# Bias splitting into three bf16 parts before the MoE: division of the work between VectorE and GpSimd, and its signalling

A Trainium2 kernel in raw Bass, reviewed for correctness before it was run.

## The reference

~~~python
import jax, jax.numpy as jnp
from jax import lax
import numpy as np
D_MODEL = 1024
BATCH = 1
SEQ = 256
DEPTH = 1
DEC_BATCH = 8
DEC_SEQ = 8
PAST_LEN = 2048
PAGE_SIZE = 128
MIX_WIDTH = D_MODEL
POOL_WIDTH = MIX_WIDTH // 2
POOL_WINDOWS = (2, 4, 8, 16)
POOL_GROUPS = len(POOL_WINDOWS)
POOL_GROUP_DIM = POOL_WIDTH // POOL_GROUPS
POOL_MAX = max(POOL_WINDOWS)
DN_WIDTH = MIX_WIDTH - POOL_WIDTH
DN_HEAD_DIM = 128
DN_HEADS = DN_WIDTH // DN_HEAD_DIM
CONV_W = 4
DN_CHUNK = 64
IN_WIDTH = POOL_WIDTH + 4 * DN_WIDTH + 2 * DN_HEADS
N_EXPERTS = 32
TOP_K = 4
D_FF = D_MODEL
SWIGLU_LIMIT = 7.0
SWIGLU_ALPHA = 1.702
MOE_BLOCK = 128
PLE_DIM = 256
NORM_EPS = 1e-6
kernel_name = "hybrid_pool_gdn_moe_ple_step"
def rmsnorm(x, g):
    x32 = x.astype(jnp.float32)
    y = x32 * lax.rsqrt(jnp.mean(x32 * x32, axis=-1, keepdims=True) + NORM_EPS)
    return (y * g.astype(jnp.float32)).astype(x.dtype)
def l2norm(x):
    return x * lax.rsqrt(jnp.sum(x * x, axis=-1, keepdims=True) + NORM_EPS)
def pool_mixer(u, buf, pos0, pool_w, pool_scale):
    Bn, L, _ = u.shape
    P = POOL_MAX - 1
    ext = jnp.concatenate([buf.astype(u.dtype), u], axis=1)
    cs = jnp.cumsum(ext.astype(jnp.float32), axis=1)
    cs = jnp.concatenate([jnp.zeros((Bn, 1, POOL_WIDTH), jnp.float32), cs], axis=1)
    pos = (pos0 + jnp.arange(L)).astype(jnp.float32)
    pooled = []
    for j, w in enumerate(POOL_WINDOWS):
        sl = slice(j * POOL_GROUP_DIM, (j + 1) * POOL_GROUP_DIM)
        s = cs[:, P + 1:P + 1 + L, sl] - cs[:, P + 1 - w:P + 1 - w + L, sl]
        cnt = jnp.minimum(pos + 1.0, float(w))
        pooled.append(s / cnt[None, :, None])
    pooled = jnp.concatenate(pooled, axis=-1)
    d = (pooled - u.astype(jnp.float32)).astype(u.dtype).reshape(Bn, L, POOL_GROUPS, POOL_GROUP_DIM)
    out = jnp.einsum('blgc,gcd->blgd', d, pool_w).reshape(Bn, L, POOL_WIDTH) * pool_scale
    return out, ext[:, -P:]
def chunk_gated_delta(q, k, v, g, beta, S0):
    Bn, L, H, Dk = q.shape
    Dv = v.shape[-1]
    C = min(DN_CHUNK, L)
    n = -(-L // C)
    pad = n * C - L
    def prep(t):
        t = jnp.pad(t, [(0, 0), (0, pad)] + [(0, 0)] * (t.ndim - 2))
        t = jnp.moveaxis(t, 1, 2)
        return t.reshape(t.shape[:2] + (n, C) + t.shape[3:])
    q, k, v, g, beta = prep(q), prep(k), prep(v), prep(g), prep(beta)
    g_cum = jnp.cumsum(g, axis=-1)
    causal = jnp.tril(jnp.ones((C, C), bool))
    strict = jnp.tril(jnp.ones((C, C), bool), -1)
    diff = g_cum[..., :, None] - g_cum[..., None, :]
    decay = jnp.where(causal, jnp.exp(jnp.where(causal, diff, 0.0)), 0.0)
    k_beta = k * beta[..., None]
    M = jnp.where(strict, jnp.einsum('bhnid,bhnjd->bhnij', k_beta, k) * decay, 0.0)
    A = M + jnp.eye(C, dtype=M.dtype)
    rhs = jnp.concatenate([k_beta * jnp.exp(g_cum)[..., None], v * beta[..., None]], axis=-1)
    sol = lax.linalg.triangular_solve(A, rhs, left_side=True, lower=True)
    w_c, u_c = sol[..., :Dk], sol[..., Dk:]
    qk = jnp.einsum('bhnid,bhnjd->bhnij', q, k) * decay
    q_dec = q * jnp.exp(g_cum)[..., None]
    k_dec = k * jnp.exp(g_cum[..., -1:] - g_cum)[..., None]
    g_last = jnp.exp(g_cum[..., -1])
    xs = tuple(jnp.moveaxis(t, 2, 0) for t in (w_c, u_c, q_dec, qk, k_dec, g_last))
    def step(S, inp):
        wi, ui, qi, qki, ki, gl = inp
        v_new = ui - jnp.einsum('bhcd,bhde->bhce', wi, S)
        o = jnp.einsum('bhcd,bhde->bhce', qi, S) + jnp.einsum('bhij,bhje->bhie', qki, v_new)
        S = S * gl[..., None, None] + jnp.einsum('bhcd,bhce->bhde', ki, v_new)
        return S, o
    S, o = lax.scan(step, S0, xs)
    o = jnp.moveaxis(o, 0, 2).reshape(Bn, H, n * C, Dv)[:, :, :L]
    return jnp.moveaxis(o, 1, 2), S
def gated_deltanet(qkv, z, b, a, conv_buf, S0, conv_w, a_log, dt_bias, dn_norm):
    Bn, L, _ = qkv.shape
    ext = jnp.concatenate([conv_buf.astype(qkv.dtype), qkv], axis=1)
    acc = ext[:, 0:L] * conv_w[0]
    for j in range(1, CONV_W):
        acc = acc + ext[:, j:j + L] * conv_w[j]
    conv = jax.nn.silu(acc.astype(jnp.float32))
    new_conv = ext[:, -(CONV_W - 1):]
    q, k, v = jnp.split(conv, 3, axis=-1)
    q = l2norm(q.reshape(Bn, L, DN_HEADS, DN_HEAD_DIM)) * (DN_HEAD_DIM ** -0.5)
    k = l2norm(k.reshape(Bn, L, DN_HEADS, DN_HEAD_DIM))
    v = v.reshape(Bn, L, DN_HEADS, DN_HEAD_DIM)
    beta = jax.nn.sigmoid(b.astype(jnp.float32))
    g = -jnp.exp(a_log.astype(jnp.float32)) * jax.nn.softplus(a.astype(jnp.float32) + dt_bias.astype(jnp.float32))
    o, S = chunk_gated_delta(q, k, v, g, beta, S0.astype(jnp.float32))
    o = o * lax.rsqrt(jnp.mean(o * o, axis=-1, keepdims=True) + NORM_EPS) * dn_norm.astype(jnp.float32)
    o = o * jax.nn.silu(z.astype(jnp.float32)).reshape(Bn, L, DN_HEADS, DN_HEAD_DIM)
    return o.reshape(Bn, L, DN_WIDTH).astype(qkv.dtype), new_conv, S.astype(S0.dtype)
def moe_ffn(h, router_w, router_b, w_gate, b_gate, w_up, b_up, w_down, b_down):
    shp = h.shape
    x2d = h.reshape(-1, shp[-1])
    T = x2d.shape[0]
    logits = (x2d @ router_w + router_b).astype(jnp.float32)
    top_vals, top_idx = lax.top_k(logits, TOP_K)
    gates = jax.nn.softmax(top_vals, axis=-1).reshape(-1)
    flat_e = top_idx.reshape(-1).astype(jnp.int32)
    TK = T * TOP_K
    order = jnp.argsort(flat_e, stable=True).astype(jnp.int32)
    sorted_e = flat_e[order]
    sorted_tok = order // TOP_K
    counts = jnp.bincount(flat_e, length=N_EXPERTS).astype(jnp.int32)
    padded = (counts + MOE_BLOCK - 1) // MOE_BLOCK * MOE_BLOCK
    pad_end = jnp.cumsum(padded)
    pad_start = pad_end - padded
    start = jnp.cumsum(counts) - counts
    dest = pad_start[sorted_e] + jnp.arange(TK, dtype=jnp.int32) - start[sorted_e]
    n_blocks = -(-TK // MOE_BLOCK) + N_EXPERTS
    P = n_blocks * MOE_BLOCK
    slot_tok = jnp.full((P,), T, jnp.int32).at[dest].set(sorted_tok)
    slot_gate = jnp.zeros((P,), jnp.float32).at[dest].set(gates[order])
    block_e = jnp.minimum(jnp.searchsorted(pad_end, jnp.arange(n_blocks) * MOE_BLOCK, side='right'), N_EXPERTS - 1)
    x_pad = jnp.concatenate([x2d, jnp.zeros((1, shp[-1]), x2d.dtype)], axis=0)
    xb = x_pad[slot_tok].reshape(n_blocks, MOE_BLOCK, shp[-1])
    def expert_block(args):
        xblk, e = args
        gt = jnp.minimum(xblk @ w_gate[e] + b_gate[e], SWIGLU_LIMIT)
        up = jnp.clip(xblk @ w_up[e] + b_up[e], -SWIGLU_LIMIT, SWIGLU_LIMIT)
        hid = (up + 1.0) * (gt * jax.nn.sigmoid(SWIGLU_ALPHA * gt))
        return hid @ w_down[e] + b_down[e]
    yb = lax.map(expert_block, (xb, block_e)).reshape(P, shp[-1])
    y = jax.ops.segment_sum(yb * slot_gate[:, None].astype(yb.dtype), slot_tok, num_segments=T + 1)[:T]
    return y.reshape(shp)
def hybrid_layer(x, p, pool_buf, conv_buf, ssm0, pos0, ln_mix, w_in, pool_w, pool_scale, conv_w, a_log,
                 dt_bias, dn_norm, w_out, ln_moe, router_w, router_b, w_gate, b_gate, w_up, b_up, w_down,
                 b_down, ln_ple, w_ple_gate, w_ple):
    h = rmsnorm(x, ln_mix)
    proj = h @ w_in
    o0 = POOL_WIDTH
    o1 = o0 + 3 * DN_WIDTH
    o2 = o1 + DN_WIDTH
    o3 = o2 + DN_HEADS
    u, qkv, z, b, a = proj[..., :o0], proj[..., o0:o1], proj[..., o1:o2], proj[..., o2:o3], proj[..., o3:]
    pool_out, new_pool = pool_mixer(u, pool_buf, pos0, pool_w, pool_scale)
    dn_out, new_conv, new_ssm = gated_deltanet(qkv, z, b, a, conv_buf, ssm0, conv_w, a_log, dt_bias, dn_norm)
    x = x + jnp.concatenate([pool_out, dn_out], axis=-1) @ w_out
    x = x + moe_ffn(rmsnorm(x, ln_moe), router_w, router_b, w_gate, b_gate, w_up, b_up, w_down, b_down)
    gate = jax.nn.sigmoid((rmsnorm(x, ln_ple) @ w_ple_gate).astype(jnp.float32)).astype(x.dtype)
    x = x + (p @ w_ple) * gate
    return x, new_pool, new_conv, new_ssm
def setup_inputs(seed: int = 0) -> dict:
    key = jax.random.key(seed)
    ks = iter(jax.random.split(key, 40))
    def nrm(shape, scale):
        return jax.random.normal(next(ks), shape, jnp.float32) * scale
    dt = jnp.exp(jax.random.uniform(next(ks), (DEPTH, DN_HEADS), jnp.float32, np.log(1e-3), np.log(1e-1)))
    return {
        'x_prompt': nrm((BATCH, SEQ, D_MODEL), 1.0),
        'x_sample': nrm((DEC_BATCH, DEC_SEQ, D_MODEL), 1.0),
        'state_pool': nrm((DEPTH, DEC_BATCH, POOL_MAX - 1, POOL_WIDTH), 1.0),
        'state_conv': nrm((DEPTH, DEC_BATCH, CONV_W - 1, 3 * DN_WIDTH), 1.0),
        'state_ssm': nrm((DEPTH, DEC_BATCH, DN_HEADS, DN_HEAD_DIM, DN_HEAD_DIM), 0.1),
        'p_prompt': nrm((DEPTH, BATCH, SEQ, PLE_DIM), 1.0),
        'p_sample': nrm((DEPTH, DEC_BATCH, DEC_SEQ, PLE_DIM), 1.0),
        'ln_mix': 1.0 + nrm((DEPTH, D_MODEL), 0.02),
        'w_in': nrm((DEPTH, D_MODEL, IN_WIDTH), D_MODEL ** -0.5),
        'pool_w': nrm((DEPTH, POOL_GROUPS, POOL_GROUP_DIM, POOL_GROUP_DIM), POOL_GROUP_DIM ** -0.5),
        'pool_scale': 1.0 + nrm((DEPTH, POOL_WIDTH), 0.1),
        'conv_w': nrm((DEPTH, CONV_W, 3 * DN_WIDTH), CONV_W ** -0.5),
        'a_log': jnp.log(jax.random.uniform(next(ks), (DEPTH, DN_HEADS), jnp.float32, 1.0, 16.0)),
        'dt_bias': dt + jnp.log(-jnp.expm1(-dt)),
        'dn_norm': 1.0 + nrm((DEPTH, DN_HEAD_DIM), 0.02),
        'w_out': nrm((DEPTH, MIX_WIDTH, D_MODEL), MIX_WIDTH ** -0.5),
        'ln_moe': 1.0 + nrm((DEPTH, D_MODEL), 0.02),
        'router_w': nrm((DEPTH, D_MODEL, N_EXPERTS), D_MODEL ** -0.5),
        'router_b': nrm((DEPTH, N_EXPERTS), 0.01),
        'w_gate': nrm((DEPTH, N_EXPERTS, D_MODEL, D_FF), D_MODEL ** -0.5),
        'b_gate': nrm((DEPTH, N_EXPERTS, D_FF), 0.01),
        'w_up': nrm((DEPTH, N_EXPERTS, D_MODEL, D_FF), D_MODEL ** -0.5),
        'b_up': nrm((DEPTH, N_EXPERTS, D_FF), 0.01),
        'w_down': nrm((DEPTH, N_EXPERTS, D_FF, D_MODEL), D_FF ** -0.5),
        'b_down': nrm((DEPTH, N_EXPERTS, D_MODEL), 0.01),
        'ln_ple': 1.0 + nrm((DEPTH, D_MODEL), 0.02),
        'w_ple_gate': nrm((DEPTH, D_MODEL, D_MODEL), D_MODEL ** -0.5),
        'w_ple': nrm((DEPTH, PLE_DIM, D_MODEL), PLE_DIM ** -0.5),
        'final_norm': 1.0 + nrm((D_MODEL,), 0.02),
    }
def reference(x_prompt, x_sample, state_pool, state_conv, state_ssm, p_prompt, p_sample, ln_mix, w_in,
              pool_w, pool_scale, conv_w, a_log, dt_bias, dn_norm, w_out, ln_moe, router_w, router_b,
              w_gate, b_gate, w_up, b_up, w_down, b_down, ln_ple, w_ple_gate, w_ple, final_norm):
    hp, hs = x_prompt, x_sample
    Bp = x_prompt.shape[0]
    pool_p, conv_p, ssm_p, pool_s, conv_s, ssm_s = [], [], [], [], [], []
    for i in range(DEPTH):
        lw = (ln_mix[i], w_in[i], pool_w[i], pool_scale[i], conv_w[i], a_log[i], dt_bias[i], dn_norm[i],
              w_out[i], ln_moe[i], router_w[i], router_b[i], w_gate[i], b_gate[i], w_up[i], b_up[i],
              w_down[i], b_down[i], ln_ple[i], w_ple_gate[i], w_ple[i])
        zero_pool = jnp.zeros((Bp, POOL_MAX - 1, POOL_WIDTH), x_prompt.dtype)
        zero_conv = jnp.zeros((Bp, CONV_W - 1, 3 * DN_WIDTH), x_prompt.dtype)
        zero_ssm = jnp.zeros((Bp, DN_HEADS, DN_HEAD_DIM, DN_HEAD_DIM), state_ssm.dtype)
        hp, a1, b1, c1 = hybrid_layer(hp, p_prompt[i], zero_pool, zero_conv, zero_ssm, 0, *lw)
        hs, a2, b2, c2 = hybrid_layer(hs, p_sample[i], state_pool[i], state_conv[i], state_ssm[i], PAST_LEN, *lw)
        pool_p.append(a1)
        conv_p.append(b1)
        ssm_p.append(c1)
        pool_s.append(a2)
        conv_s.append(b2)
        ssm_s.append(c2)
    y_prompt = rmsnorm(hp, final_norm)
    y_sample = rmsnorm(hs, final_norm)
    return (y_prompt, y_sample, jnp.stack(pool_p), jnp.stack(conv_p), jnp.stack(ssm_p),
            jnp.stack(pool_s), jnp.stack(conv_s), jnp.stack(ssm_s))
_drawn_inputs = setup_inputs
def setup_inputs(seed=0):
    import zlib
    import numpy as np
    out = dict(_drawn_inputs(seed))
    spreads = {}
    factors = {'dn_norm': 2.791,
     'router_b': 2.723,
     'b_gate': 8.0,
     'b_up': 27.334,
     'b_down': 8.0,
     'ln_ple': 160.231,
     'final_norm': 20.489}
    for name, (base, spread) in spreads.items():
        noise = np.random.default_rng([zlib.crc32(name.encode()), seed]).standard_normal(out[name].shape)
        drawn = base * np.exp(spread * noise) if base else spread * noise
        out[name] = __import__('jax').numpy.asarray(drawn.astype(out[name].dtype))
    for name, factor in factors.items():
        out[name] = (out[name] * factor).astype(out[name].dtype)
    return out
~~~

## The kernel before

This version passed the check below.

Parts that the change does not touch are left out, as marked.

~~~python
from contextlib import ExitStack
import concourse.bass as bass
from concourse import mybir
F32 = mybir.dt.float32
I32 = mybir.dt.int32
BF16 = mybir.dt.bfloat16
ALU = mybir.AluOpType
ACT = mybir.ActivationFunctionType
AX_X = mybir.AxisListType.X
P = 128
D_MODEL = 1024
KT = D_MODEL // P
SEQ = 256
DB, DS = 8, 8
NSAMP = DB * DS
T = SEQ + NSAMP
TILES = [(0, P), (P, P), (SEQ, NSAMP)]
NT = len(TILES)
POOL_W = 512
WINDOWS = (2, 4, 8, 16)
PG = len(WINDOWS)
PH = max(WINDOWS) - 1
HEADS = 4
CONV = 4
CH = CONV - 1
QKV_T = 3 * HEADS
IN_W = POOL_W + 4 * HEADS * P + 2 * HEADS
NB_IN = 5
E = 32
TOPK = 4
FF = 1024
LIMIT = 7.0
ALPHA = 1.702
PLE = 256
EPS = 1e-6
CAP = 64
PAIRS = E // 2
TURNS = PAIRS // 2
MID = TURNS // 2
EPAD = E + 2
RING = 8
SLOT = 4096
CPM = 4
CPP = 3 * CPM
NCH = PAIRS * CPP
TURN = 2 * CPP
UEW = (PH + SEQ) + DB * (PH + DS)
QEW = (CH + SEQ) + DB * (CH + DS)
LEVELS = 7
OV_MAX = (T * TOPK - 1) // CAP
OV_PER = 4
OV_GROUPS = -(-OV_MAX // OV_PER)
OV_SLOTS = OV_PER * OV_GROUPS
OV_OFF = [CAP, CAP + P]
OV_CHUNKS = 6
IN_ORDER = [2, 1, 3, 0, 4]
VU = [12, 13, 14, 15, 0, 1, 2, 3]
NORMED = [4, 5, 6, 7, 0, 1, 2, 3]
ORDER = [0, 2, 1]
# ... lines 60 to 67 left out
def trunk_kernel(nc, d, o):
    with ExitStack() as ctx:
        def sb(name, shape, dt=F32):
            return ctx.enter_context(nc.sbuf_tensor(name, shape, dt))
        def sem(name):
            return ctx.enter_context(nc.semaphore(name))
        ring = sb("ring", [P, RING, SLOT])
        X = sb("x_resid", [P, NT * D_MODEL])
        H = sb("h_region", [P, QKV_T * T])
        HT = sb("ht_region", [P, KT * T])
        Q = sb("q_region", [P, QKV_T * QEW])
        U = sb("u_region", [P, PG * UEW])
        Z = sb("z_region", [P, 2 * D_MODEL])
# ... lines 81 to 99 left out
        PS = ctx.enter_context(nc.psum_tensor("ps", [P, 8, 512], F32))
# ... lines 101 to 109 left out
        VEC = {"ln_mix": 0, "ln_moe": 8, "ln_ple": 16, "pool_scale": 24, "dn_norm": 28, "conv_w": 29}
# ... lines 111 to 173 left out
        SgT = [H[:, 3072 + 384 * b:3456 + 384 * b].rearrange("p (t s) -> p t s", t=NT) for b in range(2)]
        bias3 = Z[0:3 * E, 0:1536].bitcast(BF16)
        biases = [bias3[:, m * FF:(m + 1) * FF] for m in range(3)]
        bias_f = ring[0:3 * E, 4, 0:3072]
        def rt(i):
            return Q[:, T + i * 96:T + 96 + i * 96].rearrange("p (t e) -> p t e", t=NT)
        logT = Q[0:E, 0:T]
        Lg, gtm, eqm, cum, sel, exq = (rt(i) for i in range(6))
        m8 = Q[:, 1700:1724].rearrange("p (t e) -> p t e", t=NT)
        ngt = Q[:, 1724:1727]
        den = Q[:, 1727:1730]
# ... lines 185 to 212 left out
        fnb_in = sem("fnb_in")
        out_done = sem("out_done")
        chunk_used = sem("chunk_used")
        ov_used = sem("ov_used")
        ov_filled = [sem(f"ov_filled{b}") for b in range(2)]
        ov_drained = [sem(f"ov_drained{b}") for b in range(2)]
        win_used = sem("win_used")
        filled = [sem(f"filled{b}") for b in range(8)]
        drained = [sem(f"drained{b}") for b in range(8)]
        consts = sem("consts")
        h_ready = sem("h_ready")
        ext_zero = sem("ext_zero")
        acc_ready = sem("acc_ready")
        ct_ready = sem("ct_ready")
        sq_ready = sem("sq_ready")
        norm_ready = sem("norm_ready")
        d_ready = sem("d_ready")
        v_step = sem("v_step")
        a_step = sem("a_step")
        g_step = sem("g_step")
        v_mark = sem("v_mark")
        a_mark = sem("a_mark")
        VM = {n: i + 1 for i, n in enumerate(
            ["ba", "sp_in", "g", "gcs"] + [f"diff{t}" for t in range(NT)] + [f"U{t}" for t in range(NT)]
            + ["kd", "rs0", "rs2", "rs1", "S2", "x20", "h20", "x22", "h22", "split", "x21", "h21", "m8", "sel", "gates", "S0", "ybuf_zero", "table",
               "sel_mid", "ybuf_zero_mid"] + [f"moe{t}" for t in range(NT)] + [f"h3{t}" for t in range(NT)] + [f"y{w}{t}" for t in range(NT) for w in ("", "out")])}
        AM = {n: i + 1 for i, n in enumerate(
            ["ss", "exps", "ea", "lg", "gexp"] + [f"E{t}" for t in range(NT)]
            + [f"ss2{t}" for t in ORDER] + ["exq"] + [f"ss3{t}" for t in range(NT)] + [f"ss4{t}" for t in range(NT)])}
        g_ready = sem("g_ready")
        small_zero = sem("small_zero")
        inv_ready = sem("inv_ready")
        root_ready = sem("root_ready")
        acc_pool = sem("acc_pool")
        vmasked = sem("vmasked")
        packed = sem("packed")
        poolw_in = sem("poolw_in")
        pool_stored = sem("pool_stored")
        ssm_stored = sem("ssm_stored")
        hist_stored = sem("hist_stored")
        s0_stored = sem("s0_stored")
        v_loop = sem("v_loop")
        v_ov = sem("v_ov")
        pair_sel = sem("pair_sel")
        g_act = sem("g_act")
        sig_act = sem("sig_act")
        up_act = sem("up_act")
        y_act = sem("y_act")
        ovy_act = sem("ovy_act")
        hid_act = sem("hid_act")
        ov_sel = sem("ov_sel")
        ovg_act = sem("ovg_act")
        ovs_act = sem("ovs_act")
        ovh_act = sem("ovh_act")
        uses, fills = {}, [0] * 8
        def use(name, bank):
            uses[name] = (bank, fills[bank])
            fills[bank] += 1
        rr = [0]
# ... lines 272 to 295 left out
        for s in range(1, LEVELS):
# ... lines 297 to 303 left out
            if s == 2:
                nxt("R2k")
                nxt("R2q")
        for n in ["v0", "v2", "S1", "o0", "kS1", "o2", "qS1", "v1", "oT0", "o1", "oT2", "S2",
                  "op00", "op01", "oT1", "op20", "op21", "op10", "rT00", "rT01", "rT20", "rT21", "op11",
                  "ns0a", "ns0b", "ns1a", "ns1b", "rT10", "rT11"]:
# ... lines 310 to 363 left out
        def _(sp):
# ... lines 365 to 384 left out
                             d["w_in"][0, :, b * 512:(b + 1) * 512].rearrange("(k p) c -> p k c", p=P)
                             ).then_inc(win_in[i], 16)
            sp.dma_start(wrout[:, :, :], d["router_w"][0].rearrange("(k p) e -> p k e", p=P)).then_inc(smalls_in, 16)
            sp.wait_ge(h_ready, NT)
            sp.dma_start(poolw, d["pool_w"][0].rearrange("g c e -> c g e")).then_inc(poolw_in, 16)
            is_drained(sp, "vec"), is_drained(sp, "sc"), is_drained(sp, "sp")
            sp.dma_start(s0, d["state_ssm"][0].rearrange("b h d e -> d b h e")).then_inc(s0_in, 16)
            sp.dma_start(ring[:, 5, :].rearrange("p (k f) -> p k f", k=4),
                         d["w_out"][0, 0:512].rearrange("(k p) f -> p k f", p=P)).then_inc(wout_in, 16)
            for c in range(4):
                sp.wait_ge(win_used, c + 1)
                load_chunk(sp, c, 0, chunk_in[c])
            sp.wait_ge(hist_stored, 16 * 4)
            sp.dma_start(ring[:, 6, :].rearrange("p (k f) -> p k f", k=4),
                         d["w_out"][0, 512:1024].rearrange("(k p) f -> p k f", p=P)).then_inc(wout_in, 16)
            is_drained(sp, "oT0")
            for t in ORDER:
                t0, n = TILES[t]
                src = d["x_prompt"][0, t0:t0 + n] if t < 2 else d["x_sample"].rearrange("b s d -> (b s) d")
                sp.dma_start(x3[0:n, t, :], src).then_inc(xagain_in[t], 16)
            is_drained(sp, "oT2"), is_drained(sp, "oT1")
            for m, n in enumerate(("b_gate", "b_up", "b_down")):
                for part in range(3):
                    sp.dma_start(bias_f[part * E:(part + 1) * E, m * FF:(m + 1) * FF], d[n][0]).then_inc(bias_in, 16)
            sp.wait_ge(v_mark, VM["split"])
            load_chunk(sp, 4, 0, chunk_in[4])
            for c in range(5, 8):
                if c < 7:
                    is_filled(sp, "op11")
                else:
                    sp.wait_ge(s0_stored, 16)
                load_chunk(sp, c, 0, chunk_in[c])
            def turn_loads(lo, hi):
                with sp.Fori(lo, hi - 1) as i:
                    for c in range(TURN):
                        cc = (c + RING) % TURN
                        e = i * 4 + 4 * ((c + RING) // TURN) + 2 * (cc // CPP)
                        sp.wait_ge(chunk_used, i * TURN + c + 1)
                        load_chunk(sp, cc, e, chunk_in[cc])
                for c in range(TURN - RING):
                    cc = c + RING
                    sp.wait_ge(chunk_used, (hi - 1) * TURN + c + 1)
                    load_chunk(sp, cc, 4 * (hi - 1) + 2 * (cc // CPP), chunk_in[cc])
            turn_loads(0, MID)
            sp.nop().then_inc(ov_used, OV_CHUNKS)
            sp.wait_ge(v_mark, VM["table"])
            n_ov = sp.value_load(ov_n[0:1, 0:1], min_val=0, max_val=OV_MAX)
            with sp.Fori(0, OV_GROUPS) as grp:
                with sp.If(grp * OV_PER < n_ov):
# ... lines 434 to 456 left out
            for t, (t0, n) in enumerate(TILES):
                sp.wait_ge(v_mark, VM[f"yout{t}"])
                dst = o[0][0, t0:t0 + n] if t < 2 else o[1].rearrange("b s d -> (b s) d")
                sp.dma_start(dst, h3[0:n, t, :]).then_inc(out_done, 16)
# ... lines 461 to 463 left out
        @block.gpsimd
        def _(pool):
            step = chain(pool, g_step)
            g = nc.gpsimd
            step(g.memset(ident[:, :], 0.0))
# ... lines 469 to 501 left out
            for part in range(3):
                rows = slice(part * E, (part + 1) * E)
                step(g.tensor_copy(ident3[rows, :], ident[rows, part * E:part * E + EPAD]))
            step(g.memset(rank[:, E:EPAD, :], -1.0))
            step(g.memset(gate[:, E:EPAD, :], 0.0), consts)
            pool.wait_ge(h_ready, NT)
            is_drained(pool, "sc")
            for c in [4, 5, 6, 7, 0, 1, 2, 3, 8, 9, 10, 11]:
                is_drained(pool, f"pr{c + 4}")
                step(g.tensor_copy(clast[:, c, :].rearrange("p (b r) -> p b r", b=DB),
                                   sample_cols(qe, c, CH, DS, CH)), packed)
            is_drained(pool, "sp")
            for c in range(PG):
                is_drained(pool, f"pr{c}")
                step(g.tensor_copy(ulast[:, c, :].rearrange("p (b r) -> p b r", b=DB),
                                   sample_cols(ue, c, PH)), packed)
            for c in range(PG):
                if c:
                    pool.wait_ge(acc_pool, c)
                src = ue[:, c, :]
                for k in range(c + 1):
                    off = 1 << k
                    dst = (ptmp[:, :], ptmp2)[(c - k) % 2]
                    step(g.tensor_copy(dst[:, 0:off], src[:, 0:off]))
                    step(g.tensor_tensor(dst[:, off:UEW], src[:, off:UEW], src[:, 0:UEW - off], ALU.add),
                         g_ready if k == c else None)
                    src = dst
            pool.wait_ge(s0_in, 16)
            is_drained(pool, "egs")
            is_filled(pool, "kqs")
            for h in range(HEADS):
                step(g.tensor_tensor(s0[:, :, h, :], s0[:, :, h, :],
                                     egs[:, h, :].unsqueeze(2).broadcast_to([P, DB, P]), ALU.mult), g_ready)
            is_drained(pool, "v2")
            is_drained(pool, f"QT20")
            is_filled(pool, "o2")
            for h in range(HEADS):
                if h:
                    is_filled(pool, f"ns{h - 1}b")
                step(g.tensor_tensor(vmask, vN[0:NSAMP, 2, h, :].unsqueeze(1).broadcast_to([NSAMP, DB, P]),
                                     seg[:, 0:NSAMP:DS].unsqueeze(2).broadcast_to([NSAMP, DB, P]), ALU.mult), vmasked)
        @block.scalar
        def _(act):
            step = chain(act, a_step)
            a = nc.scalar
            rooted = [0]
            def root(ap):
                rooted[0] += 1
                act.wait_ge(inv_ready, rooted[0])
                step(a.activation(ap, ap, ACT.Sqrt), root_ready)
            def copy(out, in_, name):
                is_filled(act, name)
                step(a.activation(out, in_, ACT.Copy), dsem(name), uses[name][1] + 1)
            for t, (t0, n) in enumerate(TILES):
                act.wait_ge(x_in[t], 16)
                act.wait_ge(small_zero, 1)
                step(a.activation(h3[0:n, t, :], x3[0:n, t, :], ACT.Square, accum_out=ss[0:n, t:t + 1]),
                     a_mark if t == NT - 1 else None, AM["ss"] if t == NT - 1 else None)
            root(rstd[:, :])
            copy(vecs[:, :], bank("vec")[:, 0:77], "vec")
            act.wait_ge(ext_zero, PG + QKV_T)
            is_filled(act, "sc")
            scv = bank("sc")[:, 0:QKV_T * DB * CH].rearrange("p (c b r) -> p c b r", c=QKV_T, b=DB)
            for c in range(QKV_T):
                ins = a.activation(sample_cols(qe, c, CH, 0, CH), scv[:, c], ACT.Copy)
                step(ins, dsem("sc") if c == QKV_T - 1 else None, uses["sc"][1] + 1)
# ... lines 568 to 579 left out
            def evacuate(c):
# ... lines 581 to 588 left out
                step(a.activation(sample_cols(v, cc, hist), src[:, SEQ:T].rearrange("p (b s) -> p b s", b=DB),
                                  ACT.Copy), dsem(name), uses[name][1] + 1)
            act.wait_ge(v_mark, VM["ba"])
            step(a.activation(beta[:, :, :], beta[:, :, :], ACT.Exp, scale=-1.0), a_mark, AM["exps"])
            act.wait_ge(smalls_in, 64)
            step(a.activation(alog, alog, ACT.Exp), a_mark, AM["ea"])
            act.wait_ge(v_mark, VM["sp_in"])
            step(a.activation(tmp12[:, :, :], tmp12[:, :, :], ACT.Exp, scale=-1.0))
            step(a.activation(tmp12[:, :, :], tmp12[:, :, :], ACT.Ln, bias=1.0), a_mark, AM["lg"])
# ... lines 598 to 606 left out
            silu_conv(prev.pop(0))
            act.wait_ge(v_mark, VM["gcs"])
            step(a.activation(egc[:, :, :], gc[:, :, :], ACT.Exp))
            step(a.activation(kdec[:, :, :], kdec[:, :, :], ACT.Exp))
# ... lines 611 to 638 left out
            for t, (t0, n) in enumerate(TILES):
                act.wait_ge(v_mark, VM[f"diff{t}"])
                step(a.activation(scratch[t][0], scratch[t][0], ACT.Exp), a_mark, AM[f"E{t}"])
            for t, (t0, n) in enumerate(TILES):
# ... lines 643 to 645 left out
            for t in ORDER:
                root(tmp12[0:TILES[t][1], t, :])
            act.wait_ge(v_mark, VM["S2"])
            act.dma_start(o[4][0, 0].rearrange("h d e -> d h e"), S1).then_inc(ssm_stored, 16)
            for t in ORDER:
                t0, n = TILES[t]
                act.wait_ge(v_mark, VM[f"x2{t}"])
                step(a.activation(h3[0:n, t, :], x3[0:n, t, :], ACT.Square, accum_out=ss[0:n, t:t + 1]),
                     a_mark, AM[f"ss2{t}"])
                root(rstd[0:n, t:t + 1])
            is_filled(act, "lg")
            step(a.activation(logT, bank("lg")[0:E, 0:T], ACT.Identity, bias=rb), dsem("lg"), uses["lg"][1] + 1)
            act.wait_ge(v_mark, VM["m8"])
            step(a.activation(exq[:, :, :], exq[:, :, :], ACT.Exp), a_mark, AM["exq"])
            def first_pair(r_):
                if r_ == 0:
                    act.wait_ge(v_mark, VM["S0"])
                    act.dma_start(o[7][0].rearrange("b h d e -> d b h e"), s0).then_inc(s0_stored, 16)
                copy(xg[:, 0:512], bank(f"ga{r_}"), f"ga{r_}")
                copy(xg[:, 512:1024], bank(f"gb{r_}"), f"gb{r_}")
                copy(SgT[0][:, :, :], bank(f"sgt{r_}")[:, 0:384].rearrange("p (t s) -> p t s", t=NT), f"sgt{r_}")
            NSTEP = 8
# ... lines 668 to 691 left out
            turns(0, MID, bases[0])
            act.wait_ge(v_mark, VM["table"])
            n_ov = act.value_load(ov_n[0:1, 0:1], min_val=0, max_val=OV_MAX)
            with act.Fori(0, OV_GROUPS) as grp:
# ... lines 696 to 719 left out
            for t, (t0, n) in enumerate(TILES):
                act.wait_ge(v_mark, VM[f"moe{t}"])
                step(a.activation(h3[0:n, t, :], x3[0:n, t, :], ACT.Square, accum_out=ss[0:n, t:t + 1]),
                     a_mark, AM[f"ss3{t}"])
# ... lines 724 to 727 left out
            for t, (t0, n) in enumerate(TILES):
                for hf in range(2):
                    nm = f"pg{t}{hf}"
                    is_filled(act, nm)
                    step(a.activation(sg3[0:n, t, hf * 512:(hf + 1) * 512], product_of("pg", t, hf), ACT.Sigmoid),
                         dsem(nm), uses[nm][1] + 1)
                act.wait_ge(v_mark, VM[f"y{t}"])
                step(a.activation(h3[0:n, t, :], x3[0:n, t, :], ACT.Square, accum_out=ss[0:n, t:t + 1]),
                     a_mark, AM[f"ss4{t}"])
                root(rstd[0:n, t:t + 1])
        @block.tensor
        def _(pe):
# ... lines 740 to 762 left out
            def transposes(prefix, ready=None, order=range(NT)):
                for t in order:
                    t0, n = TILES[t]
                    if ready:
                        pe.wait_ge(v_mark, VM[f"{ready}{t}"])
                    for hf in range(2):
                        ps = fill(f"{prefix}{t}{hf}")
# ... lines 770 to 802 left out
            pe.wait_ge(consts, 3)
            pe.wait_ge(v_mark, VM["g"])
            ps = fill("gcs")
            for t, (L, one, t0, n) in enumerate(tilepart):
# ... lines 807 to 868 left out
            for t, (t0, n) in enumerate(TILES):
                pe.wait_ge(v_mark, VM[f"U{t}"])
                ps = fill(f"T{t}")
                for h in range(HEADS):
# ... lines 873 to 881 left out
            for s in range(1, LEVELS):
# ... lines 883 to 898 left out
                if s == 2:
                    is_drained(pe, "kqs")
                    for nm, q in (("R2k", 1), ("R2q", 0)):
# ... lines 902 to 904 left out
                        last.then_inc(fsem(nm), 1)
            pe.wait_ge(v_mark, VM["kd"])
            is_drained(pe, f"QT{LEVELS - 1}0")
            per_head("v0", P, P, lambda h: scratch[0][3][:, h, :], lambda h: vN[:, 0, h, :])
# ... lines 909 to 920 left out
            def turn_outputs(t):
                t0, n = TILES[t]
                pe.wait_ge(v_mark, VM[f"rs{t}"])
                ps = fill(f"oT{t}")
                for h in range(HEADS):
# ... lines 926 to 960 left out
            turn_outputs(2)
            per_head("S2", P, P, lambda h: kN[:, 1, h, :], lambda h: vN[:, 1, h, :])
            pe.wait_ge(wout_in, 32)
            for g in range(PG):
# ... lines 965 to 985 left out
            state_update(2)
            pe.wait_ge(v_mark, VM["sel"])
            ps = fill("rk")
            for t in range(NT):
                for u in range(t):
                    mm(ps[:, t * E:(t + 1) * E], ones[:, :], sel[:, u, :], start=(u == 0), stop=False)
                mm(ps[:, t * E:(t + 1) * E], strict[:, :], sel[:, t, :], start=(t == 0), stop=True)
            for u in range(NT):
                last = mm(ps[:, NT * E:(NT + 1) * E], ones[:, :], sel[:, u, :], start=(u == 0), stop=(u == NT - 1))
            last.then_inc(fsem("rk"), 1)
            def gather(k0, fills, s_ready):
                for hf in range(2):
                    ps, sm_ = fills(k0 + hf)
                    for t in range(NT):
                        last = mm(ps, Ssel[:, t, :], h3[:, t, hf * 512:(hf + 1) * 512], start=(t == 0), stop=(t == NT - 1))
                    last.then_inc(sm_, 1)
            def turn(k0, fills, src):
                for hf in range(2):
                    ps, sm_ = fills(k0 + hf)
                    for k in range(4):
                        c0 = (hf * 4 + k) * P
                        last = tr(ps[:, k * P:(k + 1) * P], src[:, c0:c0 + P])
                    last.then_inc(sm_, 1)
            state_update(3)
            pe.wait_ge(v_mark, VM["split"])
            def first_pair(r_):
                names = [f"{n}{r_}" for n in ("ga", "gb", "xta", "xtb", "sgt")]
                gather(0, lambda k: (fill(names[k]), fsem(names[k])), None)
                is_drained(pe, names[0]), is_drained(pe, names[1])
                turn(2, lambda k: (fill(names[k]), fsem(names[k])), xg)
                ps = fill(names[4])
                for t in range(NT):
                    last = tr(ps[:, t * P:(t + 1) * P], Sgat[:, t, :])
                last.then_inc(fsem(names[4]), 1)
                for n in names[2:]:
                    is_drained(pe, n)
            for s in (g_act, up_act, y_act):
                pe.nop().then_inc(s, 1)
            def turns(lo, hi, base):
                with pe.Fori(lo, hi) as i:
                    for half in range(2):
                        pair = i * 2 + half
                        def aux(k):
                            l = 13 * half + k
                            b, m = 6 + l % 2, l // 2
                            pe.wait_ge(drained[b], base[b] + m + i * 13)
                            return PS[:, b, :], filled[b]
                        def product(c0, b0, lhs, bias):
                            for hf in range(2):
# ... lines 1035 to 1057 left out
                        pe.wait_ge(y_act, pair + 1)
                        pe.wait_ge(v_mark, VM["ybuf_zero" if lo == 0 else "ybuf_zero_mid"])
                        for t, (t0, n) in enumerate(TILES):
                            for hf in range(2):
# ... lines 1062 to 1092 left out
            for s in ov_drained:
                pe.nop().then_inc(s, 1)
            pe.wait_ge(v_mark, VM["table"])
            n_ov = pe.value_load(ov_n[0:1, 0:1], min_val=0, max_val=OV_MAX)
            with pe.Fori(0, OV_GROUPS) as grp:
                with pe.If(grp * OV_PER < n_ov):
                    with pe.Fori(0, OV_PER) as jj:
                        j = grp * OV_PER + jj
                        with pe.If(j < n_ov):
# ... lines 1102 to 1138 left out
                            scatter(lambda t, hf: ovaux(8 + 2 * t + hf), SgT[0])
            pe.wait_ge(v_mark, VM["sel_mid"])
            for s in ov_drained:
                pe.wait_ge(s, n_ov * 7 + 1)
# ... lines 1143 to 1164 left out
        def _(dve):
# ... lines 1166 to 1168 left out
            roots = [0]
            def mark(ins, name):
                marked[0] += 1
                assert VM[name] == marked[0], (name, VM[name], marked[0])
                ins.then_inc(v_mark, 1)
                dve.wait_ge(v_mark, marked[0])
            def drain(ins, name):
                step(ins, dsem(name), uses[name][1] + 1)
# ... lines 1177 to 1257 left out
            for c, w in enumerate(WINDOWS):
# ... lines 1259 to 1265 left out
                step(v.scalar_tensor_tensor(out=u1, in0=ptmp[:, PH + w:PH + SEQ], scalar=1.0 / w, in1=u1,
                                            op0=ALU.mult, op1=ALU.subtract))
                u2 = sample_cols(ue, c, PH)
                step(v.scalar_tensor_tensor(out=u2, in0=sample_cols(pv, 0, PH), scalar=1.0 / w, in1=u2,
                                            op0=ALU.mult, op1=ALU.subtract), d_ready)
                step(v.memset(small[:, 159:160], 0.0), acc_pool)
            for g in range(PG):
# ... lines 1273 to 1276 left out
            for t, (t0, n) in enumerate(TILES):
                D = scratch[t][0]
                is_filled(dve, f"G{t}")
                drain(v.tensor_tensor(D, ps4(f"G{t}", n, n), over(gc[0:n, t, :], HEADS, n), ALU.subtract), f"G{t}")
                mark(v.tensor_scalar(D, D, 0.0, None, ALU.min), f"diff{t}")
            for t, (L, one, t0, n) in enumerate(tilepart):
                D, At, N, Um, Tm, Pm = scratch[t]
# ... lines 1284 to 1290 left out
                step(v.tensor_tensor(Pm, N, heads(lmask[0:n, 0, 0:n], n), ALU.mult))
                mark(v.tensor_tensor(Um, heads(ident[0:n, 0:n], n), Pm, ALU.subtract), f"U{t}")
            is_filled(dve, "kqs")
            drain(v.tensor_copy(kqS, bank("kqs").rearrange("p (h t) -> p h t", h=HEADS)), "kqs")
# ... lines 1295 to 1297 left out
            for s in range(1, LEVELS):
# ... lines 1299 to 1304 left out
                for t in ts:
                    n = TILES[t][1]
                    for nm, m in ((f"Q{s}{t}", 4), (f"QT{s}{t}", 3)):
                        if nm in uses:
                            is_filled(dve, nm)
                            drain(v.tensor_tensor(scratch[t][m], scratch[t][m], ps4(nm, n, n), ALU.subtract), nm)
                if s == 3:
                    is_drained(dve, "vN2")
                    dve.wait_ge(a_mark, AM["gexp"])
                    is_filled(dve, "R2k")
                    step(v.tensor_tensor(oN[2], ps4("R2k", NSAMP, P), over(egc[0:NSAMP, 2, :], HEADS, P), ALU.mult))
                    drain(v.tensor_tensor(vN[0:NSAMP, 2], vN[0:NSAMP, 2], oN[2], ALU.subtract), "R2k")
                    is_filled(dve, "R2q")
                    drain(v.tensor_tensor(qS2, ps4("R2q", NSAMP, P), over(egc[0:NSAMP, 2, :], HEADS, P), ALU.mult),
                          "R2q")
                if s == 4:
                    for t, (t0, n) in enumerate(TILES):
                        is_drained(dve, f"kN{t}")
                        ins = v.tensor_tensor(kN[0:n, t], kN[0:n, t], over(kdec[0:n, t, :], HEADS, P), ALU.mult)
                        mark(ins, "kd") if t == NT - 1 else step(ins)
            def new_value(t, name):
                n = TILES[t][1]
# ... lines 1327 to 1336 left out
            def output_scale(t):
                n = TILES[t][1]
                roots[0] += 1
                dve.wait_ge(root_ready, roots[0])
                mark(v.tensor_tensor(oN[t][0:n], oN[t][0:n], over(tmp12[0:n, t, :], HEADS, P), ALU.mult), f"rs{t}")
            def output_turned(t):
                t0, n = TILES[t]
# ... lines 1344 to 1355 left out
            step(v.tensor_tensor(E1, ps4("kS1", P, P), over(egc[:, 1, :], HEADS, P), ALU.mult))
            drain(v.tensor_tensor(vN[:, 1], vN[:, 1], E1, ALU.subtract), "kS1")
            is_filled(dve, "o0")
            drain(v.tensor_copy(oN[0], ps4("o0", P, P)), "o0")
# ... lines 1360 to 1374 left out
            step(v.tensor_tensor(S1, S1, over(egl[:, 1, :], HEADS, P), ALU.mult))
            is_filled(dve, "S2")
            mark(v.tensor_tensor(S1, S1, ps4("S2", P, P), ALU.add), "S2")
            drain(v.tensor_copy(oss[:, 0:1], bank("S2")[:, 0:1]), "S2")
            def state_add(h):
                dve.wait_ge(g_ready, PG + h + 1)
                for q in range(2):
                    nm = f"ns{h}{'ab'[q]}"
                    is_filled(dve, nm)
                    sv = s0[:, 4 * q:4 * q + 4, h, :]
                    drain(v.tensor_tensor(sv, sv, ps4(nm, P, P), ALU.add), nm)
            output_turned(1)
            def add_projection(t):
                t0, n = TILES[t]
                dve.wait_ge(xagain_in[t], 16)
                for hf in range(2):
                    nm = f"op{t}{hf}"
                    is_filled(dve, nm)
                    xs = x3[0:n, t, hf * 512:(hf + 1) * 512]
                    drain(v.tensor_tensor(xs, product_of("op", t, hf), xs, ALU.add), nm)
                mark(v.memset(H[64:P, 2048:3072], 0.0) if t == 2 else v.memset(small[:, 159:160], 0.0), f"x2{t}")
            def second_norm(t):
                t0, n = TILES[t]
                dve.wait_ge(a_mark, AM[f"ss2{t}"])
                rsqrt_of(rstd[0:n, t:t + 1], ss[0:n, t:t + 1], 1.0 / D_MODEL)
                mark(v.tensor_scalar(h3[0:n, t, :], x3[0:n, t, :], rstd[0:n, t:t + 1], None, ALU.mult), f"h2{t}")
            add_projection(0)
            second_norm(0)
            second, third = slice(E, 2 * E), slice(2 * E, 3 * E)
            dve.wait_ge(bias_in, 16 * 9)
            step(v.tensor_copy(bias3, bias_f))
            step(v.tensor_tensor(bias3[second], bias_f[second], bias3[second], ALU.subtract))
            add_projection(2)
            second_norm(2)
            step(v.tensor_tensor(bias_f[third], bias_f[third], bias3[third], ALU.subtract))
            step(v.tensor_copy(bias3[third], bias_f[third]))
            mark(v.tensor_tensor(bias3[third], bias_f[third], bias3[third], ALU.subtract), "split")
            evac_hT("rT", "ln_moe", ORDER[:2])
            add_projection(1)
            second_norm(1)
            state_add(0)
            evac_hT("rT", "ln_moe", ORDER[2:])
            state_add(1)
            step(v.memset(Lg[:, :, :], 0.0))
            is_filled(dve, "lgT")
            for t, (t0, n) in enumerate(TILES):
                ins = v.tensor_copy(Lg[0:n, t, :], bank("lgT")[0:n, t * E:(t + 1) * E])
                drain(ins, "lgT") if t == NT - 1 else step(ins)
            for t in range(NT):
                step(v.max(m8[:, t, :], Lg[:, t, :]))
            mark(v.tensor_tensor(exq[:, :, :], Lg[:, :, :], m8[:, :, 0:1].broadcast_to([P, NT, E]), ALU.subtract), "m8")
            kth = m8[:, :, TOPK - 1:TOPK].broadcast_to([P, NT, E])
            step(v.tensor_tensor(gtm[:, :, :], Lg[:, :, :], kth, ALU.is_gt))
            step(v.tensor_tensor(eqm[:, :, :], Lg[:, :, :], kth, ALU.is_equal))
            step(v.tensor_reduce(ngt, gtm[:, :, :], AX_X, ALU.add))
            for t in range(NT):
                step(v.tensor_tensor_scan(cum[:, t, :], ones[:, 0:E], eqm[:, t, :], 0.0, ALU.mult, ALU.add))
            step(v.tensor_tensor(cum[:, :, :], cum[:, :, :], ngt.unsqueeze(2).broadcast_to([P, NT, E]), ALU.add))
            step(v.tensor_scalar(cum[:, :, :], cum[:, :, :], float(TOPK), None, ALU.is_le))
            step(v.tensor_tensor(eqm[:, :, :], eqm[:, :, :], cum[:, :, :], ALU.mult))
            step(v.tensor_tensor(sel[:, :, :], gtm[:, :, :], eqm[:, :, :], ALU.add))
            mark(v.memset(sel[NSAMP:P, NT - 1, :], 0.0), "sel")
            dve.wait_ge(a_mark, AM["exq"])
            step(v.tensor_tensor(exq[:, :, :], exq[:, :, :], sel[:, :, :], ALU.mult))
            step(v.tensor_reduce(den, exq[:, :, :], AX_X, ALU.add))
            step(v.tensor_scalar(den, den, 1e-30, None, ALU.max))
            step(v.reciprocal(den, den))
            mark(v.tensor_tensor(gate[:, 0:E, :].rearrange("p e t -> p t e"), exq[:, :, :],
                                 den.unsqueeze(2).broadcast_to([P, NT, E]), ALU.mult), "gates")
            is_filled(dve, "rk")
            rkv = bank("rk")[:, 0:NT * E].rearrange("p (t e) -> p t e", t=NT)
            rankv = rank[:, 0:E, :].rearrange("p e t -> p t e")
            step(v.scalar_tensor_tensor(out=exq[:, :, :], in0=rkv, scalar=1.0, in1=sel[:, :, :],
                                        op0=ALU.add, op1=ALU.mult))
            step(v.tensor_scalar(rankv, exq[:, :, :], -1.0, None, ALU.add))
# ... lines 1450 to 1464 left out
            def first_pair(r_):
                e = 4 * MID * r_
                a1, a2, a3 = select(None, None, 0, rank[:, e:e + 2, :], gate[:, e:e + 2, :], ident3[:, e:e + 2])
                step(run(a1)), step(run(a2))
                mark(run(a3), "sel_mid") if r_ else step(run(a3), pair_sel)
                if r_ == 0:
                    state_add(2)
                    state_add(3)
                    mark(v.memset(oss[:, 0:1], 0.0), "S0")
                for nm, k0 in ((f"xta{r_}", 0), (f"xtb{r_}", 4)):
                    is_filled(dve, nm)
                    drain(v.tensor_tensor(*scaled_turn(bank(nm), k0)), nm)
                mark(v.memset(ybuf, 0.0), "ybuf_zero_mid" if r_ else "ybuf_zero")
                is_filled(dve, f"sgt{r_}")
            first_pair(0)
# ... lines 1480 to 1494 left out
            step(v.tensor_copy(ov_e[:, :], ove_f))
            mark(v.tensor_copy(ov_n[:, :], pos[:, 63:64]), "table")
            def turns(lo, hi, base):
                with dve.Fori(lo, hi) as i:
                    VPP = 3 + 2
# ... lines 1500 to 1617 left out
_INS = ['x_prompt', 'x_sample', 'state_pool', 'state_conv', 'state_ssm', 'p_prompt', 'p_sample', 'ln_mix', 'w_in',
        'pool_w', 'pool_scale', 'conv_w', 'a_log', 'dt_bias', 'dn_norm', 'w_out', 'ln_moe', 'router_w', 'router_b',
        'w_gate', 'b_gate', 'w_up', 'b_up', 'w_down', 'b_down', 'ln_ple', 'w_ple_gate', 'w_ple', 'final_norm']
_OUTS = [(1, SEQ, D_MODEL), (DB, DS, D_MODEL), (1, 1, PH, POOL_W), (1, 1, CH, QKV_T * P), (1, 1, HEADS, P, P),
         (1, DB, PH, POOL_W), (1, DB, CH, QKV_T * P), (1, DB, HEADS, P, P)]
def kernel(**inputs):
# ... lines 1624 to 1629 left out
    for name in _INS:
        a = _np.ascontiguousarray(inputs[name])
        arrays[f"in_{name}"] = a
        d[name] = nc.dram_tensor(f"in_{name}", a.shape, _mybir.dt.from_np(a.dtype), kind="ExternalInput").ap()
    o = [nc.dram_tensor(f"out_{i}", shape, _mybir.dt.float32, kind="ExternalOutput").ap()
# ... lines 1635 to 1639 left out
~~~

## The change

The expert biases are held as three bf16 parts so that one bf16 matmul can add them at close to fp32 precision. The change takes the three dependent steps that make the last part off VectorE, which sits on the critical path between the second norms, and gives them to GpSimd, which is waiting between its first and second masked-value products. VectorE announces the first two parts with a new mark `parts`. GpSimd announces the end of the split with its own semaphore `split`, which the chunk-4 load and TensorE now wait for.

~~~diff
--- before.py
+++ after.py
@@ -233,9 +233,9 @@
         v_mark = sem("v_mark")
         a_mark = sem("a_mark")
         VM = {n: i + 1 for i, n in enumerate(
             ["ba", "sp_in", "g", "gcs"] + [f"diff{t}" for t in range(NT)] + [f"U{t}" for t in range(NT)]
-            + ["kd", "rs0", "rs2", "rs1", "S2", "x20", "h20", "x22", "h22", "split", "x21", "h21", "m8", "sel", "gates", "S0", "ybuf_zero", "table",
+            + ["kd", "rs0", "rs2", "rs1", "S2", "x20", "h20", "parts", "x22", "h22", "x21", "h21", "m8", "sel", "gates", "S0", "ybuf_zero", "table",
                "sel_mid", "ybuf_zero_mid"] + [f"moe{t}" for t in range(NT)] + [f"h3{t}" for t in range(NT)] + [f"y{w}{t}" for t in range(NT) for w in ("", "out")])}
         AM = {n: i + 1 for i, n in enumerate(
             ["ss", "exps", "ea", "lg", "gexp"] + [f"E{t}" for t in range(NT)]
             + [f"ss2{t}" for t in ORDER] + ["exq"] + [f"ss3{t}" for t in range(NT)] + [f"ss4{t}" for t in range(NT)])}
@@ -243,8 +243,9 @@
         small_zero = sem("small_zero")
         inv_ready = sem("inv_ready")
         root_ready = sem("root_ready")
         acc_pool = sem("acc_pool")
+        split = sem("split")
         vmasked = sem("vmasked")
         packed = sem("packed")
         poolw_in = sem("poolw_in")
         pool_stored = sem("pool_stored")
@@ -405,9 +406,9 @@
             is_drained(sp, "oT2"), is_drained(sp, "oT1")
             for m, n in enumerate(("b_gate", "b_up", "b_down")):
                 for part in range(3):
                     sp.dma_start(bias_f[part * E:(part + 1) * E, m * FF:(m + 1) * FF], d[n][0]).then_inc(bias_in, 16)
-            sp.wait_ge(v_mark, VM["split"])
+            sp.wait_ge(split, 1)
             load_chunk(sp, 4, 0, chunk_in[4])
             for c in range(5, 8):
                 if c < 7:
                     is_filled(sp, "op11")
@@ -539,8 +540,14 @@
                 if h:
                     is_filled(pool, f"ns{h - 1}b")
                 step(g.tensor_tensor(vmask, vN[0:NSAMP, 2, h, :].unsqueeze(1).broadcast_to([NSAMP, DB, P]),
                                      seg[:, 0:NSAMP:DS].unsqueeze(2).broadcast_to([NSAMP, DB, P]), ALU.mult), vmasked)
+                if h == 0:
+                    pool.wait_ge(v_mark, VM["parts"])
+                    third = slice(2 * E, 3 * E)
+                    step(g.tensor_tensor(bias_f[third], bias_f[third], bias3[third], ALU.subtract))
+                    step(g.tensor_copy(bias3[third], bias_f[third]))
+                    step(g.tensor_tensor(bias3[third], bias_f[third], bias3[third], ALU.subtract), split)
         @block.scalar
         def _(act):
             step = chain(act, a_step)
             a = nc.scalar
@@ -1006,9 +1013,9 @@
                         c0 = (hf * 4 + k) * P
                         last = tr(ps[:, k * P:(k + 1) * P], src[:, c0:c0 + P])
                     last.then_inc(sm_, 1)
             state_update(3)
-            pe.wait_ge(v_mark, VM["split"])
+            pe.wait_ge(split, 1)
             def first_pair(r_):
                 names = [f"{n}{r_}" for n in ("ga", "gb", "xta", "xtb", "sgt")]
                 gather(0, lambda k: (fill(names[k]), fsem(names[k])), None)
                 is_drained(pe, names[0]), is_drained(pe, names[1])
@@ -1399,17 +1406,14 @@
                 rsqrt_of(rstd[0:n, t:t + 1], ss[0:n, t:t + 1], 1.0 / D_MODEL)
                 mark(v.tensor_scalar(h3[0:n, t, :], x3[0:n, t, :], rstd[0:n, t:t + 1], None, ALU.mult), f"h2{t}")
             add_projection(0)
             second_norm(0)
-            second, third = slice(E, 2 * E), slice(2 * E, 3 * E)
+            second = slice(E, 2 * E)
             dve.wait_ge(bias_in, 16 * 9)
             step(v.tensor_copy(bias3, bias_f))
-            step(v.tensor_tensor(bias3[second], bias_f[second], bias3[second], ALU.subtract))
+            mark(v.tensor_tensor(bias3[second], bias_f[second], bias3[second], ALU.subtract), "parts")
             add_projection(2)
             second_norm(2)
-            step(v.tensor_tensor(bias_f[third], bias_f[third], bias3[third], ALU.subtract))
-            step(v.tensor_copy(bias3[third], bias_f[third]))
-            mark(v.tensor_tensor(bias3[third], bias_f[third], bias3[third], ALU.subtract), "split")
             evac_hT("rT", "ln_moe", ORDER[:2])
             add_projection(1)
             second_norm(1)
             state_add(0)
~~~

## The check

The check is the build for the chip, then a run in the instruction-level simulator with its race detector on. The run must end, and the outputs must be finite and agree with the reference within bounds. The ways it can end:

A. it passes
B. a data race: two accesses to the same memory (SBUF, PSUM or DRAM) that nothing orders, a PSUM bank conflict among them
C. a semaphore race: a wait that different increments can meet, or an increment or clear that is not ordered with a wait and can change what the wait sees
D. deadlock or hang: instructions wait on each other for ever, whether the build finds the cycle, the simulator stops, or the run times out
E. NaN or inf turns up in an output or on the way
F. wrong values: finite, but they differ from the reference by more than the check allows
G. a read of memory that was never written or still holds another tile's data, or an access out of bounds
H. the build refuses the kernel: no space, an operand or instruction that the hardware rules do not allow, or a check of the builder such as low-precision accumulation
I. the chip stops the program with an error

## The review, before the run

**Mark numbering.** `mark` asserts `VM[name] == marked[0]`, so the list must follow VectorE's program order. That order is now `S2`, `x20`, `h20`, `parts`, `x22`, `h22`, `x21`, `h21`, `m8`. The edited list reads the same. The total is unchanged, with one name removed and one added, so later marks keep consistent numbers. No visible line still uses `VM["split"]`.

**bias3 (Z, rows 0 to 95).**
- VectorE writes all rows with `v.tensor_copy(bias3, bias_f)` and then rows 32 to 63 under `parts`.
- GpSimd writes rows 64 to 95 only after `pool.wait_ge(v_mark, VM["parts"])`. The copy had already completed, because `step` waits before the next instruction issues.
- TensorE reads after `pe.wait_ge(split, 1)`. That covers GpSimd directly and VectorE through the chain `parts`, then GpSimd, then `split`.
- Between `parts` and the old end of the split, nothing else could have written these rows, since the old code needed them intact there too.

**bias_f (ring slot 4).** Nine DMAs fill it. VectorE waits `bias_in` at 16*9 = 144 before `parts`, so GpSimd inherits that order. GpSimd's in-place subtract follows VectorE's reads. The chunk-4 load overwrites the slot after `sp.wait_ge(split, 1)`, which is incremented by the last of GpSimd's three operations.

**Lost ordering, the place of least trust.** The old wait also put the chunk-4 load after `x22` and `h22`; the new one may release it earlier. This matters only if work up to `h22` touches slot 4.
- `add_projection(2)` and `second_norm(2)` use `x3`, `h3`, `ss`, `rstd` and PSUM. The `w_out` halves are in slots 5 and 6.
- The projection's left operand is the remaining candidate. The old code did not order chunk 4 after `op10` or `op11`, which read that operand for another token tile. An operand in slot 4 would already have raced.
- `vmask` and `vN` are covered by the same argument, because heads 1 to 3 could already run after the chunk-4 load.

**Deadlock.**
- GpSimd blocks on `parts` after publishing `vmasked` for head 0.
- VectorE reaches `parts` after `oT1`, `op00`, `op01`, Act's `ss20` and `bias_in`. None of these needs `vmasked` 2.
- In the TensorE order the first `ns0a` comes after `op11`, and `rT20` already needs `h22`, which is past `parts`. GpSimd's wait for `ns0b` before head 1 therefore comes later than `parts` in any case.
- SP waits `split` only after it has issued every bias DMA. There is no cycle.

**Semaphore counts.** `split` gets exactly one increment, at `h == 0`, and both waits ask for 1. `v_mark` still has VectorE as its only incrementer. GpSimd's `step` already takes an extra semaphore without a value, as with `vmasked` and `packed`.

**GpSimd ordering.** The Trainium skill's page "GPSIMD Engine Reference" says that consecutive Pool instructions are no barrier between cores. Here each operation passes through `step`, which waits, and all three cover the same partitions 64 to 95.

**Hardware rules.** All operands are in SBUF, and none is in PSUM. Both inputs start at partition 64. GpSimd already writes rows at that start in the `ident3` loop. Mixed fp32 and bf16 operands on its `tensor_tensor` are new for this engine in the visible code, but the form is ordinary. The page on SBUF describes a shared port between VectorE and GpSimd as an exclusive lock, which costs time and not correctness.

**Numerics.** Row group three starts as high = bf16(b). The remainder b - high goes to `bias_f`, its bf16 rounding to `bias3`, and the difference to `bias3`. These are the same three formulas in the same order. The in-place aliasing is element by element at the same index.

**Names.** `third` is defined inside the GpSimd block, and `E`, `bias3` and `bias_f` come from enclosing scopes. A hidden use of the old mark or of VectorE's `third` would stop the build, but none is visible.

Chances: A 0.90, B 0.035, C 0.01, D 0.015, E 0.003, F 0.01, G 0.005, H 0.02, I 0.002.

Forecast: A

## The result

The version passed the check.

## Why

The run passed, so the build, the race detector and the comparison found nothing in the new division of work.

**The chain from VectorE through GpSimd to the readers.** VectorE rounds all 96 rows with `v.tensor_copy(bias3, bias_f)`, finishes rows 32 to 63 and raises `parts`. GpSimd starts after `pool.wait_ge(v_mark, VM["parts"])`, works only on rows 64 to 95, and raises `split` with its third operation. TensorE reads after `pe.wait_ge(split, 1)`. One semaphore therefore covers all three parts, because `split` can only follow `parts`.

**Ring slot 4.** `bias_f` occupies part of it until chunk 4 overwrites it. `sp.wait_ge(split, 1)` puts the load after the last reader on each engine: VectorE's subtraction on rows 32 to 63, through `parts`, and GpSimd's last subtraction. Two slips would break this.
- If `parts` sat on the copy instead of the subtraction that writes `bias3[second]`, `split` would no longer follow VectorE's read of `bias_f[second]`, and the load could race with it.
- If `split` sat on GpSimd's first or second operation, the load could race with the last subtraction.

Neither slip was run.

**The wait that became weaker.** The old mark also followed `x22` and `h22`; the new semaphore does not. On TensorE nothing is lost: `pe.wait_ge(v_mark, VM["sel"])` comes earlier in its program and names a later mark than both. On SP the chunk-4 load may now start sooner. The visible work between `parts` and `h22` is in `x3`, `h3`, `H[64:P, 2048:3072]`, `ss`, `rstd` and PSUM, with `w_out` in slots 5 and 6, and the old wait did not cover `op10` or `op11` either.

**Progress.** GpSimd issues the masked product of head 0, with `vmasked`, before it waits for `parts`. VectorE reaches `parts` without any later head: before it come `output_turned(1)`, `add_projection(0)`, `second_norm(0)` and `bias_in`, and VectorE's first `state_add` comes after it. SP issues all nine bias loads before it waits for `split`. No cycle is visible.

**Mark numbers.** `mark` asserts `VM[name] == marked[0]`. The list now has `parts` between `h20` and `x22`, where VectorE raises it. One name leaves and one enters, so marks after `h22` keep their numbers. If `parts` had stayed at the old place of `split`, the assertion would have stopped the build; that is not run.

**Values.** The three formulas of the last part are unchanged and in the same order. Each in-place operation reads and writes the same rows, and `step` chains them.

**What is not settled.** The bodies of `step`, `state_update` and TensorE's side of the projection are left out. The location of the projection's left operand and of `vmask` is not printed; the pass shows only that no conflict was found. The pass does not show how close the bias sum is to fp32, only that the outputs are within the bounds.

## On a chip

The middle part in rows 32 to 63 is rounded to bf16 by VectorE, while the copy of it subtracted in rows 64 to 95 is now rounded by GpSimd; if the two engines round differently on the chip, the parts no longer sum as closely to the bias, and nothing shown measures that. The skill page on GPSIMD asks for a wait where a Pool instruction reads what a different core wrote in the preceding one; these three operations stay on the same partitions, and in this kernel the waits in `step` order them. The same page has GpSimd share its SBUF interfaces with VectorE, so any gain in time is open.

## The review in hindsight

The forecast was right. The step that decided it was asking what the old mark had guaranteed besides the split itself. The review found that the chunk-4 load had also been held behind `x22` and `h22`, and answered this by listing buffers used up to there and by noting that the old code "did not order chunk 4 after `op10` or `op11`". It also followed `parts` through GpSimd to `split`, so that one wait covers the writes of two engines.

Two places were thinner. The TensorE side of the lost order was not worked out, although the wait on `sel` closes it in one line. The numerics paragraph compared the formulas and their aliasing; it did not note that the same middle part is now rounded by two engines, where before one engine did both.

## What to carry to other kernels

When a wait on a running count is replaced by a wait on a separate semaphore, list everything the old count implied, and check for each waiter whether it still needs it. When work moves to another engine, check that the new completion signal follows every access of both engines to the shared buffer, and that the buffer's next writer waits for it. Issue what other engines need before the new wait, and check that the producer reaches its signal without anything that comes after that wait.
